# A change to a kernel

A Trainium2 kernel in raw Bass. Each change is traced through the code before it is run; then its result is given, and at the end why.

## The inputs

From the reference program:

~~~python
D_MODEL = 1024
BATCH = 1
SEQ = 256
DEPTH = 2
GRID_W = 64
CTX_LEN = 256
A_WIDTH = D_MODEL // 4
A_GROUPS = 4
A_GDIM = A_WIDTH // A_GROUPS
CHUNK = 128
B_HEAD_DIM = 64
B_HEADS = (D_MODEL // 2) // B_HEAD_DIM
B_KV_HEADS = B_HEADS // 4
B_WIDTH = B_HEADS * B_HEAD_DIM
WINDOW = 128
BLOCK = 128
C_V_DIM = 64
C_QK_DIM = C_V_DIM // 2
C_HEADS = (D_MODEL // 4) // C_V_DIM
C_WIDTH = C_HEADS * C_V_DIM
Q_BLOCK = 128
MIX_WIDTH = A_WIDTH + B_WIDTH + C_WIDTH
PROJ_SIZES = (2 * A_WIDTH, B_WIDTH, B_KV_HEADS * B_HEAD_DIM, B_KV_HEADS * B_HEAD_DIM,
              C_HEADS * 2 * C_QK_DIM, C_HEADS * 2 * C_QK_DIM, C_WIDTH)
PROJ_WIDTH = sum(PROJ_SIZES)
D_FF = 256 * ((8 * D_MODEL // 3 + 255) // 256)
CONV_W = 3
ROPE_BASE = 10000.0
EPS = 1e-6
N_MIXERS = 2
N_HEADS = 8
KV_HEADS = 2
GROUP = N_HEADS // KV_HEADS
HEAD_DIM = D_MODEL // N_HEADS
Q_DIM = N_HEADS * HEAD_DIM
KV_DIM = KV_HEADS * HEAD_DIM
AXIS_DIM = HEAD_DIM // 2
AXIS_PAIRS = AXIS_DIM // 2
D_FF_2 = 2816
def setup_inputs(seed=0):
    out = dict(first_inputs(seed))
    for name, value in second_inputs(seed + 1).items():
        if name != "x":
            out[name + "_2"] = value
    return out
def setup_inputs(seed=0):
    import zlib
    import numpy as np
    out = dict(_drawn_inputs(seed))
    spreads = {}
    factors = {'b_ada': 3.798,
     'norm1_g': 8.0,
     'norm2_g': 8.0,
     'a_bs': 8.0,
     'b_qnorm': 8.0,
     'b_knorm': 8.0,
     'b_sink': 8.0,
     'c_qnorm': 8.0,
     'c_knorm': 8.0,
     'c_lam': 8.0,
     'c_subln': 56.928,
     'conv_b': 8.0,
     'g_pre_mix_2': 3.428,
     'g_post_mix_2': 21.528,
     'g_post_ffn_2': 23.712,
     'g_q_2': 21.843,
     'g_k_2': 23.475,
     'b_pool_2': 64.0,
     'pool_scale_2': 29.264,
     'conv_b_2': 28.447,
     'b_mod_2': 3.312,
     'g_pre_ffn_2': 7.162}
    for name, (base, spread) in spreads.items():
        noise = np.random.default_rng([zlib.crc32(name.encode()), seed]).standard_normal(out[name].shape)
        drawn = base * np.exp(spread * noise) if base else spread * noise
        out[name] = __import__('jax').numpy.asarray(drawn.astype(out[name].dtype))
    for name, factor in factors.items():
        out[name] = (out[name] * factor).astype(out[name].dtype)
    return out
~~~

## The kernel

This version passes the check below. Parts that the changes do not touch are left out, as marked.

~~~python
import math
from contextlib import ExitStack
import numpy as np
import concourse.bass as bass
from concourse import mybir
F32, F32R, BF16 = mybir.dt.float32, mybir.dt.float32r, mybir.dt.bfloat16
ALU = mybir.AluOpType
ACT = mybir.ActivationFunctionType
AX = mybir.AxisListType
P = 128
D = 1024
KT = D // P
SEQ = 256
# ... lines 14 to 16 left out
NLAYER = 4
IS_L = [True, True, False, False]
TN = [512, 512, 512, 256]
TT = [512, 256, 256, 256]
LAM_INIT = [0.8 - 0.6 * math.exp(-0.3 * i) for i in range(2)]
NEG = -float(2 ** 100)
NPROJ = [16, 16, 12, 4]
NOUT = [8, 8, 8, 0]
NUP = 2 * FT
DOWN_KT = [6, 5, 6, 5]
NDOWN = 4 * KT
LAYER_BLOCKS = [NPROJ[l] + NOUT[l] + NUP + NDOWN for l in range(NLAYER)]
BASE = [sum(LAYER_BLOCKS[:l]) for l in range(NLAYER + 1)]
# ... lines 30 to 33 left out
LAYER_TILES = [TPROJ[l] + NOUT[l] + NUP + KT for l in range(NLAYER)]
TBASE = [sum(LAYER_TILES[:l]) for l in range(NLAYER + 1)]
# ... lines 36 to 43 left out
ROUNDS = [(0, "n1"), (0, "n2"), (1, "n1"), (1, "n2"), (2, "n1"), (2, "p1"), (2, "n2"), (2, "p2"),
          (3, "n1"), (3, "p1"), (3, "n2"), (3, "p2")]
ROUND = {k: i for i, k in enumerate(ROUNDS)}
# ... lines 47 to 58 left out
POST = {k: i for i, k in enumerate([r for r in ROUNDS if r[1][0] == "p"])}
# ... lines 60 to 74 left out
LT = {"c64": 0, "s64": 256, "c32": 512, "s32": 768, "perm64": 1024, "perm32": 1152, "mask0": 1280, "mask1": 1408}
# ... lines 76 to 88 left out
    col, at = {}, 0
# ... lines 90 to 98 left out
def build(nc, A):
    ctx = ExitStack()
    with ctx:
        origin = (nc.sbuf_base + 31) // 32 * 32
        top = [origin]
        def sb(name, shape, dt=F32, at=None):
            size = 4
            for s in shape[1:]:
                size *= s
            if dt == BF16:
                size //= 2
            if at is None:
                at = top[0]
                top[0] += (size + 31) // 32 * 32
            return nc.alloc_sbuf_tensor_at(name, shape, dt, offset=at)
        X = sb("X", [P, KT, 512])
        hhat = top[0]
        HH = sb("HH", [P, KT, 512], F32R)
        HL = sb("HL", [P, KT, 512], F32R)
# ... lines 118 to 124 left out
        SQ = sb("SQ", [P, 2, 512], at=yat)
        NT = sb("NT", [P, 2, 512], at=yat + 4096)
        ACC = sb("ACC", [P, 512], at=yat + 4096)
        NORM = {512: sb("NORM512", [P, 4, 512], at=yat), 256: sb("NORM256", [P, 4, 256], at=yat + 4096)}
# ... lines 129 to 133 left out
        DER = sb("DER", [P, 4, KT, 2])
# ... lines 135 to 139 left out
        w0 = top[0]
# ... lines 141 to 144 left out
        GW = {"A": GWA, "B": sb("GWB", [P, 4, 512], at=w0 + 69632)}
# ... lines 146 to 168 left out
        TAB = sb("TAB", [P, 1536], at=w0 + 77824)
        WST = sb("WST", [P, 4, P], at=w0 + 83968)
        BS = sb("BS", [P, 2, P], at=w0 + 86016)
        BFC = sb("BFC", [P, 3, P], BF16, at=w0 + 87040)
        SM = sb("SM", [P, 576], at=w0 + 87808)
        AVS = sb("AVS", [P, 4, 256], at=w0 + 65536)
        RE = sb("RE", [P, 2, 512], at=w0 + 43008 + 4096)
        SQK = sb("SQK", [P, 10, 512], at=w0)
        SV = sb("SV", [P, 4, 256], at=w0 + 51200)
        SOT = sb("SOT", [P, 2, 1024], at=w0 + 65536)
        YB = sb("YB", [P, KT, 256], at=w0 + 57344)
# ... lines 180 to 186 stand in the diff
            return ctx.enter_context(nc.semaphore(name))
        vec_in, cst_in, x_in, ctx2_in, lam_in = sem("vec_in"), sem("cst_in"), sem("x_in"), sem("ctx2_in"), sem("lam_in")
        tab_in = [sem(f"tab_in{l}") for l in range(NLAYER)]
        raw_ready = [sem(f"raw_ready{s}") for s in range(4)]
        hi_done, lo_done, blk_used, drained = sem("hi_done"), sem("lo_done"), sem("blk_used"), sem("drained")
        mw_ready = [sem(f"mw_ready{c}") for c in range(4)]
        gw_ready = {k: sem(f"gw_ready_{k}") for k in GW}
# ... lines 194 to 199 left out
        sq_ready, stat_mm, rs_ready, rr_ready, rb_ready = (sem("sq_ready"), sem("stat_mm"), sem("rs_ready"),
                                                           sem("rr_ready"), sem("rb_ready"))
        nt_ready, nh_ready, nl_ready, resid = sem("nt_ready"), sem("nh_ready"), sem("nl_ready"), sem("resid")
# ... lines 203 to 217 left out
        c_sq, av_sq, pooled, pool_hi, post_t = sem("c_sq"), sem("av_sq"), sem("pooled"), sem("pool_hi"), sem("post_t")
        def vec(l, name, k=0, n=1):
            c = VCOL[l, name] + k
            return VEC[:, c:c + n]
# ... lines 222 to 225 left out
        def mod(l, part, kt, cond=0):
            return MOD[:, 48 * l + 8 * part + kt, cond:cond + 1]
# ... lines 228 to 268 left out
        def slots(l):
            out, nq = [], TT[l] // P
            for j in range(8 * nq):
                qt, h, kind = j // 8, j % 8 // 2, "cb"[j % 2]
                S = dict(j=j, kind=kind, qt=qt, h=h, keys=(0, 512) if qt < 2 else (256, 512), u=2 * j, first=h == 0,
# ... lines 274 to 287 left out
        SLOTS = [slots(0), slots(1)]
# ... lines 289 to 340 left out
        LATE = [k for k in ROUNDS if k == (3, "p1") or not IS_L[k[0]] and k[1] == "n2" or k == (3, "n1")]
        EARLY = {ROUND[k]: n for n, k in enumerate([k for k in ROUNDS if k not in LATE])}
        def after_norm(key):
            l, which = key
# ... lines 345 to 350 left out
        def stats_done(r):
            return sum(1 if k in EARLY else 8 for k in range(r + 1))
# ... lines 353 to 357 left out
        def _(sp):
# ... lines 359 to 364 left out
            def load(n4, s, src, kts):
                if not (isinstance(n4, int) and n4 == 0):
                    sp.wait_ge(lo_done, 4 * n4 - 3 + s)
                sp.dma_start(RAW[s][:, 0:kts, :].rearrange("p a b -> p (a b)"), src).then_inc(raw_ready[s], 16)
            def stack(l, q):
                t = proj_tokens(l, L_QK[q])
                sp.wait_ge(qc_lo, 4 * l + q + 1)
                for r in range(4):
                    h, to = 2 * (q % 2) + r % 2, 32 * (r ^ 1)
                    pairs = [(SCKH[:, h], SCKH[:, h]), (SCKL[:, h], SCKL[:, h])] if q < 2 else [(SCQ[:, h], QCL[q])]
                    for a, b in pairs:
                        sp.dma_start(a[to:to + 32, 0:t].bitcast(F32), b[32 * r:32 * r + 32, 0:t].bitcast(F32)
                                     ).then_inc(stacked[q], 16)
            for l in range(NLAYER):
                if l < 3:
                    base = sum(NPROJ[:l])
                    if l == 0:
                        for c in range(4):
                            sp.dma_start(MW[:, 2 * c:2 * c + 2].rearrange("p a b c -> p (a b c)"),
                                         A["wmod0"][P * c:P * c + P, :]).then_inc(mw_ready[c], 16)
# ... lines 385 to 399 left out
                with sp.Fori(0, KT, 1) as m:
                    for s in range(4):
                        k0 = sum(DOWN_KT[:s])
                        load(DOWN0[l] // 4 + m, s,
                             A["wdn"][bass.ds((KT * l + m) * P, P), k0 * P:(k0 + DOWN_KT[s]) * P], DOWN_KT[s])
            for kt in range(KT):
                sp.wait_ge(resid, 8 * 3 + kt + 1)
                sp.dma_start(A["out"][:, 256 * kt:256 * kt + 256], X[:, kt, 0:256]).then_inc(stored, 16)
            sp.wait_ge(stored, 16 * KT)
        @block.gpsimd
        def _(gp):
            gp.dma_start(LP[:].rearrange("p a b c -> p (a b c)"), A["lam"]).then_inc(lam_in, 16)
            def unit(g, kt):
                u, row = unit_index(g, kt), (8 * (g - 1) + kt) * P
                if unit_before(u) is not None:
                    gp.wait_ge(gw_used, unit_before(u) + 1)
                gp.dma_start(GW[HOME[u]][:].rearrange("p a b -> p (a b)"), A["wmod1"][row:row + P, :]
                             ).then_inc(gw_ready[HOME[u]], 16)
            def fetch(g, n, to, ready):
                row = (8 * (g - 1) + n // 2) * P
                gp.dma_start(to.rearrange("p a b -> p (a b)"),
                             A["wmod1"][row:row + P, 1024 * (n % 2):1024 * (n % 2) + 1024]).then_inc(ready, 16)
            def tables(l):
                if l:
                    gp.wait_ge(blk_used, BASE[l])
                if IS_L[l]:
                    gp.dma_start(TAB[:], A["tab_l"]).then_inc(tab_in[l], 16)
                    gp.dma_start(WST[:].rearrange("p a b -> p (a b)"), A["ws"][P * l:P * l + P, :]).then_inc(
                        tab_in[l], 16)
                    gp.dma_start(BS[:].rearrange("p a b -> p (a b)"), A["bs"][P * l:P * l + P, :]).then_inc(
                        tab_in[l], 16)
# ... lines 431 to 437 stand in the diff
                c = 120 + col[qk_names[l][q]]
                k = total([9, 9, 10], l) + q
                gp.wait_ge(qrr, k + 1)
                if q >= 2:
                    gp.wait_ge(qrb, k - 1)
                gp.tensor_copy(RE[:, q % 2, 0:nt * P].rearrange("p (a b) -> p a b", b=P // nh),
                               SM[:, c:c + nt * nh].unsqueeze(2).broadcast_to((P, nt * nh, P // nh))
# ... lines 445 to 454 left out
            gp.wait_ge(cst_in, 32)
            gp.wait_ge(mw_ready[3], 16)
# ... lines 457 to 461 left out
            for kt in range(1, 8):
                gp.wait_ge(blk_used, OUT0[0] + kt)
                unit(3, kt)
            gp.wait_ge(blk_used, DOWN0[0])
            for n in range(32):
                if n >= 6:
                    gp.wait_ge(weighed_v, n - 5)
# ... lines 469 to 471 left out
            gp.wait_ge(weighed_v, 32)
            unit(6, 0)
            for kt in range(1, 5):
                gp.wait_ge(blk_used, OUT0[1] + kt)
                unit(6, kt)
            gp.wait_ge(blk_used, UP0[1] + 4)
            for kt in range(5, 8):
                unit(6, kt)
            gp.dma_start(X[:, :, 256:512], A["ctx2"].rearrange("p (k t) -> p k t", k=KT)).then_inc(ctx2_in, 16)
            gp.wait_ge(blk_used, DOWN0[1])
            for kt in range(7):
                gp.wait_ge(blk_used, DOWN0[1] + 4 * kt)
# ... lines 484 to 488 left out
            for kt in range(3, 8):
                gp.wait_ge(blk_used, OUT0[2] + kt - 2)
# ... lines 491 to 493 left out
            gp.wait_ge(blk_used, UP0[2] + 4)
            for kt in range(4, 8):
                unit(9, kt)
            gp.wait_ge(blk_used, DOWN0[2])
            for kt in range(8):
                gp.wait_ge(blk_used, DOWN0[2] + min(4 * kt, 24))
# ... lines 500 to 505 left out
        def _(act):
            act_f = nc.scalar.activation
            def hi_split(n4, s, kts):
                act.wait_ge(raw_ready[s], 16 * n4 + 16)
                if not (isinstance(n4, int) and n4 == 0):
                    act.wait_ge(blk_used, 4 * n4 - 3 + s)
                act_f(WH[s][:, 0:kts, :], RAW[s][:, 0:kts, :], ACT.Copy).then_inc(hi_done, 1)
            def ahead(n):
                if n + 4 < BASE[NLAYER]:
                    hi_split((n + 4) // 4, (n + 4) % 4, block_kts(n + 4))
            def row_out(g):
# ... lines 517 to 523 left out
                    act.wait_ge(sel_done, g)
                act_f(ROW[:], GB[:], ACT.Copy).then_inc(gb_ev, 1)
            def first_squares(kt):
                if kt == 0:
                    act.wait_ge(x_in, 32)
                if kt > 2:
                    act.wait_ge(acc_done, kt - 2)
                act_f(SQ[:, kt % 2, :] if kt else ACC[:], X[:, kt, :], ACT.Square).then_inc(acc_sq, 1)
# ... lines 532 to 545 stand in the diff
                nt = (TN[l] if which == "n1" else TT[l]) // P
                act.wait_ge(stat_mm, stats_done(r))
                if r:
                    act.wait_ge(rr_ready, r)
                act_f(RS[:, 0:nt], STAT[:, 0:nt], ACT.Sqrt, scale=1.0 / D, bias=epsc).then_inc(rs_ready, 1)
            def norm_hi(key):
                l, which = key
                t = TN[l] if which == "n1" else TT[l]
                part = 0 if which == "n1" else 3
                base = norm_count[ROUND[key]]
                if key == (1, "n1"):
                    row_out(4)
                elif key == (2, "n1"):
                    act.wait_ge(gw_used, unit_index(7, 3) + 1)
# ... lines 560 to 573 stand in the diff
                            row_out(TURNED[key])
                if key != (0, "n1"):
                    roots(key)
                if key[1][0] == "n":
                    norm_hi(key)
                for n in after_norm(key):
                    ahead(n - 4)
            def warm(func):
                act_f(WARM[:, warmed[0]:warmed[0] + 1], epsc, func)
                warmed[0] += 1
            def tile_squares(l, which, m, a, bank):
# ... lines 585 to 588 left out
                if not first and (EARLY[r] or not isinstance(m, int) or m > 2):
                    act.wait_ge(acc_done, 7 * EARLY[r] + m - 2)
                out = ACC[:, 0:t] if first else SQ[:, a, 0:t]
                if not IS_L[l]:
                    act_f(out, bank[:, 0:t], ACT.Square).then_inc(acc_sq, 1)
                    return
                act.wait_ge(drained, (TOUT0[l] if which == "out" else TDOWN0[l]) + m + 1)
                if isinstance(m, int):
                    act_f(out, X[:, m, 0:t], ACT.Square).then_inc(acc_sq, 1)
                else:
                    act_f(SQ[:, a:a + 1, 0:t], X[:, bass.ds(m, 1), 0:t], ACT.Square).then_inc(acc_sq, 1)
            warmed = [0]
            def proj(l):
                col, _, _ = scols[l]
                nq = total([9, 9, 10], l)
                part = PART0[l]
                for i in range(NSLOT[l]):
                    q = i - QS[l]
                    if IS_L[l] and 0 <= q - 4 < 4:
                        k, t = q - 4, proj_tokens(l, L_QK[q - 4])
                        act.wait_ge(qnorm, nq + k + 1)
                        for h in range(2 * (k % 2), 2 * (k % 2) + 2):
                            act_f((SCKH if k < 2 else SCQ)[:, h, 0:t], QC[k][:, 0:t], ACT.Copy).then_inc(qc_hi, 1)
                    if IS_L[l] and q == 2:
                        act.wait_ge(av_sq, 2 * l + 2)
                        act_f(SM[:, 104:104 + TT[l] // 32], SM[:, 240:240 + TT[l] // 32], ACT.Sqrt, scale=1.0 / 64,
                              bias=epsc).then_inc(av_rs, 1)
                    if i < TPROJ[l] - IS_L[l]:
# ... lines 617 to 619 left out
                        if T["last"]:
                            act.wait_ge(blk_used, n + T["blocks"])
                        else:
                            part += 1
                            act.wait_ge(tile_mm, part)
                        if name in qk_names[l]:
                            if nq + q >= 2:
                                act.wait_ge(qstat, nq + q - 1)
                            act_f(SQ[:, q % 2, 0:t], bank[:, 0:t], ACT.Square).then_inc(qsq, 1)
                            act_f(qk_tile(l, q)[:, 0:t], bank[:, 0:t], ACT.Copy, scale=vec(l, qk_kind(l, name)[3])
                                  ).then_inc(drained, 1)
                        elif name[:2] == "au":
                            act_f(AU[:, int(name[2]), 0:t], bank[:, 0:t], ACT.Gelu_apprx_tanh).then_inc(drained, 1)
                        else:
                            to = {"bv": VV, "av0": AV, "v0": SV}[name]
                            nqs, w = len(T["qs"]), P * T["blocks"]
                            act_f(to[:, T["qs"][0]:T["qs"][0] + nqs, :],
                                  bank[:, 0:nqs * w].rearrange("p (a b) -> p a b", b=w),
                                  ACT.Gelu_apprx_tanh if name == "av0" else ACT.Copy).then_inc(drained, 1)
                    root, _ = lagged(l, i)
                    if root is not None:
# ... lines 641 to 644 left out
                        act_f(SM[:, c:c + w], STAT[:, c:c + w], ACT.Sqrt, scale=1.0 / {"b": 64, "c": 32, "s": P}[kind],
                              bias=epsc).then_inc(qrs, 1)
# ... lines 647 to 653 left out
                    if IS_L[l] and i == 5:
                        act.wait_ge(tab_in[l], 48)
                        for k in range(3):
                            src = ident if k == 0 else TAB[:, LT[f"mask{k - 1}"]:LT[f"mask{k - 1}"] + P]
# ... lines 658 to 664 left out
            def weave(l):
                S, nq = SLOTS[l], TT[l] // P
                ub, ib = total(NUNIT, l), total(NITEM, l)
                def exps(s):
                    nk = s["keys"][1] - s["keys"][0]
                    for m in range(2):
# ... lines 671 to 675 left out
                        act_f(PB[:, u % 4, 0:nk], SB[u % 4][:, 0:nk], ACT.Exp, bias=SM[:, 320 + s["at"] + m:321 + s["at"] + m],
                              scale=-1.0, accum_out=SM[:, 384 + s["at"] + m:385 + s["at"] + m]).then_inc(p_done, 1)
# ... lines 678 to 684 left out
                def mean_roots():
                    act.wait_ge(c_sq, total([4, 2], l) + nq)
                    act_f(SM[:, 544:544 + 4 * nq], SM[:, 528:528 + 4 * nq], ACT.Sqrt, scale=1.0 / 64,
                          bias=epsc).then_inc(c_rs, 1)
                def mix_hi(j):
                    out, src = mix_out(l, j, HH)
# ... lines 691 to 753 left out
            def w_up(l):
                t = TT[l]
                def body(i, last):
                    for j in range(2):
# ... lines 758 to 772 left out
                        if IS_L[l]:
# ... lines 774 to 777 left out
                            act_f(yv, banks[s0 + 1][:, 0:t], ACT.Identity, scale=v_w, bias=cbv).then_inc(affine, 1)
# ... lines 779 to 781 left out
                        else:
                            act.wait_ge(drained, TUP0[l] + 4 * i + s0 + 2)
                        mid = MIDH[t][:, pair, :] if isinstance(i, int) else MIDH[t][:, bass.ds(pair, 1), :]
                        act_f(mid, yv if isinstance(i, int) else Y[:, 2 * j + 1:2 * j + 2, 0:t], ACT.Copy).then_inc(
# ... lines 786 to 790 left out
            def w_down(l):
                def body(i, last):
                    if last:
                        warm(ACT.Sqrt)
                    for a in range(2):
                        for s in range(4):
                            n4 = DOWN0[l] // 4 + 2 * i + a
                            act.wait_ge(blk_used, 4 * n4 + s + 1)
                            if s == 3 and not IS_L[l]:
# ... lines 800 to 802 left out
                                src = banks[a][:, 0:256] if isinstance(i, int) else \
# ... lines 804 to 806 left out
                                act_f(yb, src, ACT.Copy, scale=gate).then_inc(drained, 1)
# ... lines 808 to 819 left out
            act_f(CV[:, 0:4 * KT], CV[:, 0:4 * KT], ACT.Silu).then_inc(cv_ready, 1)
            for l in range(2):
                act.wait_ge(lam_dots, l + 1)
                act_f(LAM[:, l, 0:2], LAM[:, l, 0:2], ACT.Exp).then_inc(lam_exp, 1)
# ... lines 824 to 828 left out
            for l in range(NLAYER):
                norm((l, "n1"))
                if l == 0:
                    for s in (1, 2, 3):
                        hi_split(0, s, 8)
                if l < 3:
                    proj(l)
                    weave(l) if IS_L[l] else attention(l)
                    w_out(l)
                else:
                    act.wait_ge(gw_used, unit_index(10, 3) + 1)
# ... lines 840 to 846 stand in the diff
                norm((l, "n2"))
                if l == 0:
                    row_out(3)
                w_up(l)
                w_down(l)
                if not IS_L[l]:
                    norm((l, "p2"))
        @block.vector
        def _(dve):
            v = nc.vector
            links = [0]
            def link(ins):
                ins.then_inc(chain, 1)
                links[0] += 1
                dve.wait_ge(chain, links[0])
            def lo_split(n4, s, kts):
                dve.wait_ge(hi_done, 4 * n4 + s + 1)
                v.tensor_tensor(WL[s][:, 0:kts, :], RAW[s][:, 0:kts, :], WH[s][:, 0:kts, :].bitcast(F32),
                                ALU.subtract).then_inc(lo_done, 1)
            def ahead(n):
                if n + 4 < BASE[NLAYER]:
                    lo_split((n + 4) // 4, (n + 4) % 4, block_kts(n + 4))
            def mod_apply(g, second):
# ... lines 870 to 873 left out
                v.tensor_tensor(m, m, t, ALU.add).then_inc(mod_add, 1)
                dve.wait_ge(mod_add, g + 1)
            def derive(l, slot):
# ... lines 877 to 885 left out
                link(ins)
            def roots(r, nt):
                dve.wait_ge(rs_ready, r + 1)
                v.reciprocal(RR[:, 0:nt], RS[:, 0:nt]).then_inc(rr_ready, 1)
                dve.wait_ge(rb_ready, r + 1)
            def norm(key):
                l, which = key
                t = TN[l] if which == "n1" else TT[l]
                r = ROUND[key]
                if key in TURNED:
# ... lines 896 to 903 stand in the diff
                        if c >= 2:
                            dve.wait_ge(resid, base + 2 * c - 2)
                        out = NORM[256][:, 2 * (c % 2):2 * (c % 2) + 2, :]
                        if key == (3, "p1"):
                            for e in range(2):
                                ins = v.scalar_tensor_tensor(out=out[:, e, :], in0=YB[:, 2 * c + e, :],
                                                             scalar=DER[:, 2, 2 * c + e, 0:1], in1=RB[:, 0:256],
                                                             op0=ALU.mult, op1=ALU.mult)
                        else:
                            ins = v.tensor_tensor(out, YB[:, 2 * c:2 * c + 2, :],
                                                  RB[:, 0:256].unsqueeze(1).broadcast_to((P, 2, 256)), ALU.mult)
                        ins.then_inc(post_t, 1)
                    def add_back(c):
                        dve.wait_ge(post_t, base // 2 + c + 1)
                        x = X[:, 2 * c:2 * c + 2, 0:256]
                        v.tensor_tensor(x, x, NORM[256][:, 2 * (c % 2):2 * (c % 2) + 2, :], ALU.add).then_inc(resid, 2)
# ... lines 920 to 923 left out
                    add_back(3)
                    for n in after_norm(key):
                        ahead(n - 4)
                    return
                slot, part = (0, 0) if which == "n1" else (1, 3)
                base = norm_count[r]
                def lo(kt):
# ... lines 931 to 938 stand in the diff
                                                     scalar=mod(l, part, kt, s), in1=HH[:, kt, cols].bitcast(F32),
                                                     op0=ALU.add, op1=ALU.subtract)
# ... lines 941 to 947 stand in the diff
                                                     scalar=DER[:, slot, kt, s:s + 1], in1=RB[:, cols],
                                                     op0=ALU.mult, op1=ALU.mult)
                    ins.then_inc(nt_ready, 1)
                    if kt >= 2:
                        lo(kt - 2)
                lo(KT - 2)
                lo(KT - 1)
                for n in after_norm(key):
                    ahead(n - 4)
            def proj(l):
# ... lines 958 to 960 left out
                def v_squares():
                    n = TT[l] // P
                    dve.wait_ge(drained, TBASE[l] + QS[l])
                    v.tensor_tensor(AVS[:, 0:n, :], AV[:, 0:n, :], AV[:, 0:n, :], ALU.mult).then_inc(av_sq, 1)
                    dve.wait_ge(av_sq, 2 * l + 1)
                    v.tensor_reduce(SM[:, 240:240 + 4 * n], AVS[:, 0:n, :].rearrange("p a (g c) -> p (a g) c", c=64),
                                    AX.X, ALU.add).then_inc(av_sq, 1)
                def v_means():
# ... lines 969 to 972 left out
                    v.tensor_tensor(o, o, SM[:, 224:224 + 4 * n].unsqueeze(2).broadcast_to((P, 4 * n, 64)),
                                    ALU.mult).then_inc(vn_ready, 1)
                def gated(b):
# ... lines 976 to 981 left out
                    v.tensor_tensor(AU[:, b, 0:t], AU[:, b, 0:t], NT[:, b, 0:t], ALU.mult).then_inc(amul, 1)
                def rope(q):
# ... lines 984 to 989 left out
                    v.tensor_tensor(x, x, NT[:, q % 2, 0:256], ALU.add).then_inc(qrope, 1)
                for i in range(NSLOT[l]):
# ... lines 992 to 1000 left out
                    if norm_q is not None:
# ... lines 1002 to 1005 left out
                        v.tensor_tensor(x, x, RB[:, 0:nt * P], ALU.mult).then_inc(qnorm, 1)
                    if root is not None:
                        if root == 0:
                            dve.wait_ge(tab_in[l], 48 if IS_L[l] else 16)
# ... lines 1010 to 1024 left out
            def weave(l):
                S, nq = SLOTS[l], TT[l] // P
# ... lines 1027 to 1095 left out
                def mix_lo(j):
                    out, src = mix_out(l, j, HL)
                    hi = mix_out(l, j, HH)[0].bitcast(F32)
# ... lines 1099 to 1186 left out
            def w_up(l):
# ... lines 1188 to 1191 left out
                def body(i, last):
                    for j in range(2):
# ... lines 1194 to 1201 left out
                        def taps(which):
                            y, b = seg(Y[:, 2 * j + which, 0:t]), seg(banks[s0 + which][:, 0:t])
                            per = 2 if IS_L[l] else 1
                            dve.wait_ge(affine, affine_base(l) + per * pair + which + 1)
                            v.scalar_tensor_tensor(out=y[:, :, 1:256], in0=b[:, :, 0:255], scalar=w(0, which),
                                                   in1=y[:, :, 1:256], op0=ALU.mult, op1=ALU.add).then_inc(tap0, 1)
                            dve.wait_ge(tap0, affine_base(l) + per * pair + which + 1)
                            v.scalar_tensor_tensor(out=y[:, :, 0:255], in0=b[:, :, 1:256], scalar=w(2, which),
                                                   in1=y[:, :, 0:255], op0=ALU.mult, op1=ALU.add).then_inc(drained, 1)
# ... lines 1211 to 1213 left out
                        if IS_L[l]:
                            taps(1)
                            dve.wait_ge(silu_done, pg + 1)
                            dve.wait_ge(drained, TUP0[l] + 4 * i + s0 + 2)
                            v.tensor_tensor(yv, yv, yg, ALU.mult).then_inc(prod, 1)
                        else:
                            dve.wait_ge(silu_done, pg + 1)
                            dve.wait_ge(blk_used, 4 * n4 + s0 + 2)
                            v.tensor_tensor(yv, banks[s0 + 1][:, 0:t], yg, ALU.mult).then_inc(drained, 1)
                        lo_split(n4 + 1, s0 + 1, DOWN_KT[s0 + 1] if last else 8)
                        dve.wait_ge(mid_hi, pg + 1)
                        if isinstance(i, int):
                            v.tensor_tensor(MIDL[t][:, pair, :], yv, MIDH[t][:, pair, :].bitcast(F32),
                                            ALU.subtract).then_inc(mid_lo, 1)
                        else:
                            v.tensor_tensor(MIDL[t][:, bass.ds(pair, 1), :], Y[:, 2 * j + 1:2 * j + 2, 0:t],
                                            MIDH[t][:, bass.ds(pair, 1), :].bitcast(F32),
                                            ALU.subtract).then_inc(mid_lo, 1)
                loop(dve, FT // 2, body)
            def weigh(n):
# ... lines 1234 to 1237 left out
                if n % 16 < 2:
                    v.tensor_scalar(acc, WINV[n % 6][:], c, None, ALU.mult).then_inc(weighed_v, 1)
                else:
                    dve.wait_ge(weighed_v, n - 1)
                    v.scalar_tensor_tensor(out=acc, in0=WINV[n % 6][:], scalar=c, in1=acc, op0=ALU.mult,
                                           op1=ALU.add).then_inc(weighed_v, 1)
            def w_down(l):
                def body(i, last):
                    for a in range(2):
                        for s in range(4):
                            n4 = DOWN0[l] // 4 + 2 * i + a
                            if s == 3 and IS_L[l]:
                                dve.wait_ge(blk_used, 4 * n4 + s + 1)
# ... lines 1251 to 1260 left out
                            if s == 0 and not (isinstance(i, int) and i == 0):
                                accumulate(l, "down", 2 * i + a - 1, 1 - a)
                            if l < 3 and a == 1 and s == 0 and isinstance(i, int) and i == 0:
                                mod_apply((3, 6, 9)[l], int(l > 0))
                if l == 0:
                    for i in range(KT // 2):
                        body(i, i == KT // 2 - 1)
# ... lines 1268 to 1312 stand in the diff
            for l in range(2):
                dve.wait_ge(lam_exp, l + 1)
                link(v.tensor_tensor(LAM[:, l, 2:3], LAM[:, l, 1:2], LAM[:, l, 0:1], ALU.subtract))
                link(v.tensor_scalar(LAM[:, l, 2:3], LAM[:, l, 2:3], -LAM_INIT[l], None, ALU.add))
                v.tensor_scalar(SK[:, l, :], vec(l, "sink", 0, 8), -1.0, None, ALU.mult)
                v.tensor_scalar(vec(l, "bq"), vec(l, "bq"), -SCALE["b"], None, ALU.mult)
                v.tensor_scalar(vec(l, "cq"), vec(l, "cq"), -SCALE["c"], None, ALU.mult)
                v.tensor_scalar(LAM[:, l, 3:4], vec(l, "subln"), 1.0 - LAM_INIT[l], None, ALU.mult).then_inc(
                    lam_ready, 1)
            link(v.tensor_scalar(vec(2, "gq"), vec(2, "gq"), -SCALE["s"], None, ALU.mult))
# ... lines 1323 to 1329 left out
            for l in range(NLAYER):
                if l:
                    derive(l, 0)
                norm((l, "n1"))
                if l == 0:
                    for s in (1, 2, 3):
                        lo_split(0, s, 8)
                if l < 3:
# ... lines 1338 to 1345 stand in the diff
                w_up(l)
                w_down(l)
                if not IS_L[l]:
                    norm((l, "p2"))
        @block.tensor
        def _(pe):
            mm = nc.tensor.matmul
            def products(s, kts, bank, t, k0=0, H=HH, L=HL, first=True, stop=True, w0=0, ready=None, ks=None):
# ... lines 1354 to 1402 left out
            def acc_sum(r, t):
                pe.wait_ge(acc_done, 7 * EARLY[r] + 7)
                for q in range(t // P):
                    ins = mm(STAT[:, q:q + 1], ACC[:, P * q:P * q + P], cst("ones"), start=True, stop=True)
                ins.then_inc(stat_mm, 1)
            def norm_sum(r, kt, a, t, first, at=0):
                late = 8 * sum(k not in EARLY for k in range(r))
                pe.wait_ge(sq_ready, late + kt + 1)
                for q in range(t // P):
                    ins = mm(STAT[:, q:q + 1], SQ[:, a, at + P * q:at + P * q + P], cst("ones"), start=first and q == 0,
                             stop=True, skip_group_check=True)
                ins.then_inc(stat_mm, 1)
            def norm_sums(key):
                l, which = key
                r = ROUND[key]
                nt = (TN[l] if which == "n1" else TT[l]) // P
# ... lines 1419 to 1425 stand in the diff
                if key in FILL_ROOT:
                    fill(*FILL_ROOT[key])
                pe.wait_ge(rr_ready, r + 1)
                for q in range(nt):
                    ins = nc.tensor.transpose(RB[:, P * q:P * q + P], RR[:, q:q + 1].broadcast_to((P, P)), ident)
                ins.then_inc(rb_ready, 1)
                if key in FILL_SPREAD:
                    fill(*FILL_SPREAD[key])
                if key == (1, "n1"):
# ... lines 1435 to 1439 left out
            def proj(l):
                names = qk_names[l]
                base = norm_count[ROUND[l, "n1"]]
                col, _, _ = scols[l]
                nq = total([9, 9, 10], l)
                def sums(q):
                    kind, nh, nt, _ = qk_kind(l, names[q])
                    pe.wait_ge(qsq, nq + q + 1)
                    if nq + q:
                        pe.wait_ge(qrs, nq + q)
                    w = {"b": cst("blk64", 0, 2), "c": cst("blk32", 0, 4), "s": cst("ones")}[kind]
                    for t in range(nt):
                        c = col[names[q]] + nh * t
                        ins = mm(STAT[:, c:c + nh], SQ[:, q % 2, P * t:P * t + P], w, start=True, stop=True)
                    ins.then_inc(qstat, 1)
# ... lines 1455 to 1461 left out
                def rotate(q):
                    kind = qk_kind(l, names[q])[0]
                    c = {"b": LT["perm64"], "c": LT["perm32"], "s": ST["perm128"]}[kind]
                    pe.wait_ge(drained, TBASE[l] + QS[l] + q + 1)
# ... lines 1466 to 1523 left out
            def weave(l):
                S, nq = SLOTS[l], TT[l] // P
# ... lines 1526 to 1672 left out
            def w_out(l):
# ... lines 1674 to 1678 left out
                for m in range(8):
                    n = OUT0[l] + m
                    pe.wait_ge(lo_done, n + 1)
                    if m >= 4:
                        pe.wait_ge(drained, TOUT0[l] + m - 3)
                    products(n % 4, 8, banks[OUT_BANKS[l][m % 4]], TT[l], first=m >= len(begun),
                             ks=begun[m] if m < len(begun) else None).then_inc(blk_used, 1)
# ... lines 1686 to 1690 left out
            def w_up(l):
                t = TT[l]
                def body(i, last):
                    n4 = UP0[l] // 4 + i
                    for s in range(4):
                        pe.wait_ge(lo_done, 4 * n4 + s + 1)
                        pe.wait_ge(drained, TUP0[l] + 4 * i + s - 3)
                        products(s, 8, banks[s], t, ready=(nl_ready, nbase) if s == 0 else None).then_inc(blk_used, 1)
                nbase = norm_count[ROUND[l, "n2"]]
# ... lines 1700 to 1702 left out
            def w_down(l):
                t = TT[l]
                def body(i, last):
                    for a in range(2):
                        n4 = DOWN0[l] // 4 + 2 * i + a
                        pe.wait_ge(drained, TDOWN0[l] + 2 * i + a - 1)
                        for s in range(4):
                            pe.wait_ge(lo_done, 4 * n4 + s + 1)
                            k0 = sum(DOWN_KT[:s])
                            products(s, DOWN_KT[s], banks[a], t, k0=k0, H=MIDH[t], L=MIDL[t], first=s == 0,
                                     stop=s == 3, ready=(mid_lo, 2 + FT * l + k0) if isinstance(i, int) and i == 0
                                     and a == 0 else None).then_inc(blk_used, 1)
# ... lines 1715 to 1731 left out
            for l in range(NLAYER):
# ... lines 1733 to 1738 left out
                else:
                    base = norm_count[ROUND[3, "n1"]]
                    for b in range(4):
                        pe.wait_ge(lo_done, BASE[3] + b + 1)
                        pe.wait_ge(nl_ready, base + 2 * b + 2)
                        for e in range(2):
                            o = 2 * b + e
                            if o >= 4:
# ... lines 1747 to 1752 stand in the diff
                w_up(l)
                w_down(l)
                if not IS_L[l]:
                    norm_sums((l, "p2"))
def _constants():
    c = np.zeros((P, NCST), np.float32)
    c[:, CCOL["ident"]:CCOL["ident"] + P] = np.eye(P)
    c[:, CCOL["ones"]] = 1
# ... lines 1761 to 1771 left out
def _rope(d):
    n = d // 4
    inv = (np.float32(10000.0) ** (-np.arange(n, dtype=np.float32) / np.float32(n))).astype(np.float32)
# ... lines 1775 to 1777 left out
    for p in range(P):
        a, part, j = (p % d) // (2 * n), (p % (2 * n)) // n, p % n
# ... lines 1780 to 1791 left out
def _layout(i):
# ... lines 1793 to 1806 left out
    at = {"au": 0, "av": 256, "bq": 512, "bk": 1024, "bv": 1152, "cq": 1280, "ck": 1536, "cv": 1792}
# ... lines 1808 to 1843 left out
    t["vec"] = f(np.concatenate(v, axis=1))
    t["lam"] = f(np.broadcast_to(i["c_lam"].reshape(1, 256), (P, 256)))
    c64, s64, p64 = _rope(64)
    c32, s32, p32 = _rope(32)
    q, k = np.arange(P)[:, None], np.arange(P)[None, :]
    m0 = np.where(k > q, -NEG, 0).astype(np.float32)
    m1 = np.where(k < q, -NEG, 0).astype(np.float32)
    t["tab_l"] = f(np.concatenate([c64, s64, c32, s32, p64, p32, m0, m1], axis=1))
    t["tab_s"] = f(np.concatenate(_rope(128), axis=1))
# ... lines 1853 to 1861 stand in the diff
    from concourse.bass_utils import run_bass_kernel_spmd
    nc = bacc.Bacc("TRN2", target_bir_lowering=False, num_devices=1)
    arrays, aps = {}, {}
    for name, a in _layout(inputs).items():
        arrays[f"in_{name}"] = a
        aps[name] = nc.dram_tensor(f"in_{name}", a.shape, mybir.dt.from_np(a.dtype), kind="ExternalInput").ap()
    aps["out"] = nc.dram_tensor("out_x", (P, KT * SEQ), F32, kind="ExternalOutput").ap()
# ... lines 1869 to 1872 left out
~~~

## The check

Each version is built for the chip and then run in the instruction-level simulator with its race detector on. The run must end, and the outputs must be finite and agree with the reference within bounds. A version can fail by a data race, a semaphore race, a deadlock, NaN or inf, wrong values, a read of memory that it has not written, or a refusal by the build. The simulator fills memory that was never written with NaN and refuses most reads of bytes that still belong to an earlier tile.

## Change 1, to the kernel above

~~~diff
--- before.py
+++ after.py
@@ -180,7 +180,7 @@
         PADW = 16 + 256
         HG = sb("HG", [P, KT, 256], at=w0)
         PW = [sb(f"PW{k}", [P, KT, PADW], at=w0 + 8192 + k * KT * PADW * 4) for k in range(3)]
-        CNT = sb("CNT", [P, 4, 256], at=w0 + 36864)
+        EDGE = sb("EDGE", [P, 4, 2, 8], at=w0 + 36864)
         banks = [ctx.enter_context(nc.psum_tensor(f"B{i}", [P, 512], F32)) for i in range(8)]
         GB, MODP, STAT, RB = banks[4], banks[5], banks[6], banks[7]
         def sem(name):
@@ -431,7 +431,7 @@
                 elif l == 2:
                     gp.dma_start(TAB[:, 0:640], A["tab_s"]).then_inc(tab_in[l], 16)
                 else:
-                    gp.dma_start(CNT[:].rearrange("p a b -> p (a b)"), A["cnt"]).then_inc(tab_in[l], 16)
+                    gp.dma_start(EDGE[:].rearrange("p a b c -> p (a b c)"), A["edge"]).then_inc(tab_in[l], 16)
             def spread(l, q):
                 col, _, _ = scols[l]
                 _, nh, nt, _ = qk_kind(l, qk_names[l][q])
@@ -532,14 +532,21 @@
             def late_squares(key, c):
                 l, which = key
                 r = ROUND[key]
-                if which[0] == "p":
-                    act.wait_ge(drained, TBASE[l] + 2 * c + 2)
-                else:
-                    act.wait_ge(resid, 8 * (POST[l - 1, "p2"] if which == "n1" else POST[l, "p1"]) + 2 * c + 2)
+                act.wait_ge(resid, 8 * (POST[l - 1, "p2"] if which == "n1" else POST[l, "p1"]) + 2 * c + 2)
                 if c >= 2:
                     act.wait_ge(stat_mm, stats_done(r) - 10 + 2 * c)
-                src = YB[:, 2 * c:2 * c + 2, :] if which[0] == "p" else X[:, 2 * c:2 * c + 2, 0:256]
-                act_f(SQ[:, c % 2, :].rearrange("p (a b) -> p a b", b=256), src, ACT.Square).then_inc(sq_ready, 2)
+                act_f(SQ[:, c % 2, :].rearrange("p (a b) -> p a b", b=256), X[:, 2 * c:2 * c + 2, 0:256], ACT.Square).then_inc(sq_ready, 2)
+            def pool_out(g):
+                done = stats_done(ROUND[3, "p1"]) - 8
+                act.wait_ge(blk_used, BASE[3] + g + 1)
+                for o in (2 * g, 2 * g + 1):
+                    if o >= 4:
+                        act.wait_ge(stat_mm, done + o - 3)
+                    act_f(SQ[:, o // 2 % 2, 256 * (o % 2):256 * (o % 2) + 256], banks[o % 4][:, 0:256], ACT.Square,
+                          scale=vec(3, "pscale", o), bias=vec(3, "bpool", o)).then_inc(sq_ready, 1)
+                for o in (2 * g, 2 * g + 1) if g < 3 else ():
+                    act_f(YB[:, o, :], banks[o % 4][:, 0:256], ACT.Identity, scale=vec(3, "pscale", o),
+                          bias=vec(3, "bpool", o)).then_inc(drained, 1)
             def roots(key):
                 l, which = key
                 r = ROUND[key]
@@ -560,14 +567,12 @@
                 for kt in range(KT):
                     act.wait_ge(nt_ready, base + kt + 1)
                     for s in range(segs[t]):
-                        if key == (3, "n1"):
-                            act_f(PW[0][:, kt, 8:264], NORM[t][:, kt % 4, :], ACT.Identity, bias=mod(l, part, kt, 0))
-                        out = HG[:, kt, :] if key == (3, "n1") else HH[:, kt, 256 * s:256 * s + 256]
+                        out = PW[0][:, kt, 8:264] if key == (3, "n1") else HH[:, kt, 256 * s:256 * s + 256]
                         ins = act_f(out, NORM[t][:, kt % 4, 256 * s:256 * s + 256],
                                     ACT.Identity, bias=mod(l, part, kt, s))
                     ins.then_inc(nh_ready, 1)
             def norm(key):
-                if key in LATE:
+                if key in LATE and key != (3, "p1"):
                     for c in range(KT // 2):
                         late_squares(key, c)
                         if c == 2 and key in TURNED:
@@ -840,7 +845,12 @@
                     for g in range(4):
                         act.wait_ge(pooled, g + 1)
                         act_f(HH[:, 2 * g:2 * g + 2, 0:256], HG[:, 2 * g:2 * g + 2, :], ACT.Copy).then_inc(pool_hi, 1)
-                    for b in range(4):
+                        if g:
+                            pool_out(g - 1)
+                        if g > 1:
+                            ahead(BASE[3] + g - 2)
+                    pool_out(3)
+                    for b in (2, 3):
                         ahead(BASE[3] + b)
                 if not IS_L[l]:
                     norm((l, "p1"))
@@ -896,8 +906,14 @@
                     mod_apply(TURNED[key], 1)
                     for slot in {(2, "n2"): (1, 3), (3, "n1"): (2,), (3, "n2"): (1, 3)}[key]:
                         derive(l, slot)
+                if key == (3, "n1"):
+                    v.memset(PW[0][:, :, 0:8], 0.0)
+                    link(v.memset(PW[0][:, :, 264:272], 0.0))
                 if r:
                     roots(r, t // P)
+                if key == (3, "n1"):
+                    pool()
+                    return
                 if which[0] == "p":
                     base = 8 * POST[key]
                     def post(c):
@@ -931,8 +947,6 @@
                     dve.wait_ge(nh_ready, base + kt + 1)
                     if key == (1, "n1") and kt == 0:
                         dve.wait_ge(wsum_mm, 2)
-                    if key == (3, "n1"):
-                        return
                     for s in range(segs[t]):
                         cols = slice(256 * s, 256 * s + 256)
                         ins = v.scalar_tensor_tensor(out=HL[:, kt, cols], in0=NORM[t][:, kt % 4, cols],
@@ -941,7 +955,7 @@
                     ins.then_inc(nl_ready, 1)
                 for kt in range(KT):
                     if kt >= 4:
-                        dve.wait_ge(nh_ready if key == (3, "n1") else nl_ready, base + kt - 3)
+                        dve.wait_ge(nl_ready, base + kt - 3)
                     for s in range(segs[t]):
                         cols = slice(256 * s, 256 * s + 256)
                         ins = v.scalar_tensor_tensor(out=NORM[t][:, kt % 4, cols], in0=X[:, kt, cols],
@@ -1268,45 +1282,61 @@
                 else:
                     loop(dve, KT // 2, body, peel=True)
                 accumulate(l, "down", 7, 1)
-            def pool(l):
+            def pool():
                 nbase = norm_count[ROUND[3, "n1"]]
+                H = PW[0]
+                def scaled(kt):
+                    if kt >= 4:
+                        dve.wait_ge(nh_ready, nbase + kt - 3)
+                    v.scalar_tensor_tensor(out=NORM[256][:, kt % 4, :], in0=X[:, kt, 0:256], scalar=DER[:, 0, kt, 0:1],
+                                           in1=RB[:, 0:256], op0=ALU.mult, op1=ALU.mult).then_inc(nt_ready, 1)
+                def sums(g):
+                    k = slice(2 * g, 2 * g + 2)
+                    dve.wait_ge(nh_ready, nbase + 2 * g + 2)
+                    a, lo, hi = H, 1, PADW
+                    link(v.tensor_tensor(PW[1][:, k, 1:PADW], H[:, k, 0:PADW - 1], H[:, k, 1:PADW], ALU.add))
+                    for n in range(g):
+                        a, b, h = PW[1 + n % 2], PW[2 - n % 2], 1 << n
+                        lo, hi = lo + h, hi - h
+                        link(v.tensor_tensor(b[:, k, lo:hi], a[:, k, lo - h:hi - h], a[:, k, lo + h:hi + h], ALU.add))
+                def less_token(g):
+                    k, h, S = slice(2 * g, 2 * g + 2), 1 << g, PW[1 + g % 2]
+                    for side, c in ((0, 8), (1, 264 - h)):
+                        link(v.tensor_tensor(S[:, k, c:c + h], S[:, k, c:c + h],
+                                             EDGE[:, g, side:side + 1, 0:h].broadcast_to((P, 2, h)), ALU.mult))
+                    v.scalar_tensor_tensor(out=HG[:, k, :], in0=S[:, k, 8:264], scalar=0.5 / h, in1=H[:, k, 8:264],
+                                           op0=ALU.mult, op1=ALU.subtract).then_inc(pooled, 1)
                 def pool_lo(g):
                     dve.wait_ge(pool_hi, g + 1)
                     v.tensor_tensor(HL[:, 2 * g:2 * g + 2, 0:256], HG[:, 2 * g:2 * g + 2, :],
                                     HH[:, 2 * g:2 * g + 2, 0:256].bitcast(F32), ALU.subtract).then_inc(nl_ready, 2)
-                v.memset(PW[0][:, :, 0:8], 0.0)
-                link(v.memset(PW[0][:, :, 264:272], 0.0))
-                dve.wait_ge(nh_ready, nbase + 8)
+                for kt in range(6):
+                    scaled(kt)
                 dve.wait_ge(tab_in[3], 16)
-                order = [(0, 1, 0), (1, 2, 1), (2, 0, 2), (0, 1, 4)]
-                lo_, hi_ = 0, PADW
-                for g, (a, b, h) in enumerate(order):
-                    k0 = 2 * g
-                    if h == 0:
-                        lo_, hi_ = 1, PADW
-                        left, right = PW[a][:, k0:, 0:PADW - 1], PW[a][:, k0:, 1:PADW]
-                    else:
-                        lo_, hi_ = lo_ + h, hi_ - h
-                        left, right = PW[a][:, k0:, lo_ - h:hi_ - h], PW[a][:, k0:, lo_ + h:hi_ + h]
-                    link(v.tensor_tensor(PW[b][:, k0:, lo_:hi_], left, right, ALU.add))
-                    s = PW[b][:, k0:k0 + 2, 8:264]
-                    link(v.tensor_tensor(s, s, CNT[:, g, :].unsqueeze(1).broadcast_to((P, 2, 256)), ALU.mult))
-                    v.tensor_tensor(HG[:, k0:k0 + 2, :], s, HG[:, k0:k0 + 2, :], ALU.subtract).then_inc(pooled, 1)
-                    if g:
-                        pool_lo(g - 1)
+                sums(0)
+                scaled(6)
+                scaled(7)
+                less_token(0)
+                for g in range(1, 4):
+                    sums(g)
+                    pool_lo(g - 1)
+                    less_token(g)
+                ahead(BASE[3])
                 pool_lo(3)
-                for o in range(KT):
-                    dve.wait_ge(blk_used, BASE[3] + o // 2 + 1)
-                    v.tensor_scalar(YB[:, o, :], banks[o % 4][:, 0:256], vec(3, "bpool", o), vec(3, "pscale", o),
-                                    ALU.add, ALU.mult).then_inc(drained, 1)
-                    if o % 2:
-                        ahead(BASE[3] + o // 2)
+                ahead(BASE[3] + 1)
+                for o in (6, 7):
+                    dve.wait_ge(sq_ready, 8 * sum(k not in EARLY for k in range(ROUND[3, "p1"])) + o + 1)
+                    v.tensor_scalar(YB[:, o, :], banks[o % 4][:, 0:256], vec(3, "pscale", o), vec(3, "bpool", o),
+                                    ALU.mult, ALU.add).then_inc(drained, 1)
+                for b in (2, 3):
+                    ahead(BASE[3] + b)
             v.memset(CV[:, 4 * KT:], 0.0).then_inc(cv_ready, 1)
             for k in range(2):
                 v.memset(LAM[:, 0, k:k + 1], 0.0).then_inc(mid_lo, 1)
             dve.wait_ge(mid_lo, 2)
             dve.wait_ge(lam_in, 16)
             dve.wait_ge(vec_in, 32)
+            v.tensor_tensor(vec(3, "bpool", 0, KT), vec(3, "bpool", 0, KT), vec(3, "pscale", 0, KT), ALU.mult)
             link(v.tensor_tensor(LPM[:], LP[:, :, 0:4:2, :], LP[:, :, 1:4:2, :], ALU.mult))
             for l in range(2):
                 v.tensor_reduce(LAM[:, l, 0:2], LPM[:, l], AX.X, ALU.add).then_inc(lam_dots, 1)
@@ -1338,8 +1368,6 @@
                     proj(l)
                     weave(l) if IS_L[l] else attention(l)
                     w_out(l)
-                else:
-                    pool(l)
                 if not IS_L[l]:
                     norm((l, "p1"))
                 norm((l, "n2"))
@@ -1419,7 +1447,7 @@
                 if r == 0:
                     acc_sum(r, 512)
                 elif key in LATE:
-                    for kt in range(KT):
+                    for kt in range(6 if key == (3, "p1") else 0, KT):
                         if kt == 6 and key in TURNED:
                             mod_turn(TURNED[key])
                         norm_sum(r, kt, kt // 2 % 2, 256, kt == 0, 256 * (kt % 2))
@@ -1747,6 +1775,8 @@
                                 pe.wait_ge(drained, TBASE[3] + o - 3)
                             ins = products(b, 2, banks[o % 4], 256, k0=2 * b, w0=2 * e)
                         ins.then_inc(blk_used, 1)
+                        for kt in (2 * b - 2, 2 * b - 1) if b else ():
+                            norm_sum(ROUND[3, "p1"], kt, kt // 2 % 2, 256, kt == 0, 256 * (kt % 2))
                 if not IS_L[l]:
                     norm_sums((l, "p1"))
                 norm_sums((l, "n2"))
@@ -1853,9 +1883,12 @@
     t["ws"] = f(i["a_ws"].transpose(0, 3, 1, 2).reshape(2 * P, 4 * P))
     t["bs"] = f(np.repeat(i["a_bs"].reshape(2, 2, 2, P), 64, axis=2).transpose(0, 2, 1, 3).reshape(2 * P, 2 * P))
     tt = np.arange(SEQ)
-    cnt = [np.minimum(tt + w // 2, SEQ) - np.maximum(tt - w // 2, 0) for w in (2, 4, 8, 16)]
-    inv = (1.0 / np.stack(cnt)).astype(np.float32).reshape(1, -1)
-    t["cnt"] = f(np.broadcast_to(inv, (P, 4 * SEQ)))
+    edge = np.ones((4, 2, 8), np.float32)
+    for g in range(4):
+        h = 1 << g
+        cnt = (np.minimum(tt + h, SEQ) - np.maximum(tt - h, 0)).astype(np.float32)
+        edge[g, 0, 0:h], edge[g, 1, 0:h] = 2 * h / cnt[0:h], 2 * h / cnt[SEQ - h:]
+    t["edge"] = f(np.broadcast_to(edge.reshape(1, -1), (P, 64)))
     return t
 def kernel(**inputs):
     import concourse.bacc as bacc
~~~

### Trace

1. Hunks in order.
- `CNT` [P,4,256] becomes `EDGE` [P,4,2,8] at `w0 + 36864`, still loaded on `tab_in[3]`.
- ScalarE `late_squares` loses its "p" branch. New `pool_out(g)` squares `banks[o % 4]` into `SQ` (`sq_ready`) and, for g < 3, writes `YB` (`drained`).
- `norm_hi((3,"n1"))` writes only `PW[0][:, kt, 8:264]`.
- ScalarE `norm` skips `late_squares` for (3,"p1").
- The ScalarE layer-3 loop interleaves `pool_out` and `ahead`.
- VectorE `norm`: the pad memsets move in, `pool()` is called after `roots`, and two (3,"n1") cases go.
- `pool()` is rewritten with `scaled`, `sums`, `less_token`, and a drain for o = 6, 7.
- A start-up multiply `bpool *= pscale` is added.
- PE: `norm_sum` kt 0..5 of (3,"p1") moves into the pool loop.
- The host builds `edge`.

2. Window arithmetic. `sums(g)` first writes `PW[1]` columns 1..271 as H[i-1]+H[i]. For g = 3, n = 0 gives PW[1]→PW[2] on 2..270, n = 1 gives PW[2]→PW[1] on 4..268, and n = 2 gives PW[1]→PW[2] on 8..264 (lo 8, hi 265, reading 4..260 and 12..268, all written). The result lies in `PW[1 + g % 2]`: PW1, PW2, PW1, PW2, matching `S`. The window is [i-h, i+h), width 2h. The count is short for t < h and for t > 256-h, both inside the edge columns `8:8+h` and `264-h:264`. `2*h/cnt` times `0.5/h` is 1/cnt. `PW[0]` is now never overwritten, so `H[:, k, 8:264]` is still the token. `EDGE` is 256 bytes at 36864, above the PW end of 8192 + 3·8704 = 34304. The arithmetic agrees.

3. Bias. The old drain computed (x+b)·s. The new one computes x·s + b', with b' = b·s written once at start-up. That multiply has no `then_inc`, but the next instruction is `link`ed, and the Trainium skill, PSUM — Partial Sum Buffer, gives VectorE's queue as strict FIFO. The ScalarE readers sit behind `blk_used` of layer 3, far down the chain. Values and order hold.

4. Pad memsets. They now run before `roots` of (3,"n1") and overwrite bytes at `w0 + 8192` onward, an overlay region. VectorE has already passed `norm((2,"p2"))`, which follows layer 2's down matmuls through `drained` and the statistics. The other tenants of that range are in left-out lines. `link` orders the pads before `sums(0)`.

5. `NORM` against `SQ`. `NORM[256]` occupies `yat + 4096` to `yat + 8192` and `SQ` occupies `yat` to `yat + 4096`, so they are disjoint. `scaled(4)` waits `nh_ready >= nbase+1`, and `scaled(7)` waits nbase+4, the readers of slots 0 and 3. `sums(3)` waits nbase+8. `nt_ready` still gains 8, and `nl_ready` gains 4·2.

6. Deadlock check. ScalarE runs: copy g0; copy g1, `pool_out(0)`; copy g2, `pool_out(1)`, `ahead(B)`; copy g3, `pool_out(2)`, `ahead(B+1)`; `pool_out(3)`, with B = `BASE[3]`. `pool_out(0)` needs `blk_used` B+1, so PE b = 0, so `pool_lo(0)`, which VectorE issues in trip g = 1 after `pool_hi` 1. `pool_out(2)` needs PE b = 2, which waits `drained` T+1 and T+2 from `pool_out(0)`, T = `TBASE[3]`. It also needs `stat_mm` done+1 and done+2, issued after b = 1 on `sq_ready` late+1, late+2. `pool_out(3)` needs done+3 and done+4, issued after b = 2. VectorE `ahead(B)` waits `hi_done` B+5 from ScalarE's g = 2 trip, which needs only `pool_lo(1)`. The `lo_done` for b ≤ 3 predates the loop. No cycle forms.

7. `SQ` reuse. o = 4 writes `SQ[:, 0, 0:256]`, last read by `norm_sum` kt 0 (done+1), and o = 7 writes `SQ[:, 1, 256:512]`, read by kt 3 (done+4). The waits `done + o - 3` match. `norm_sum` now interleaves with matmuls into banks 0..3, while `STAT` is bank 6, so the written bits there are untouched. `STAT` is overwritten only after the (3,"n1") root, which precedes `norm_hi` on ScalarE and so `nh_ready`, `pooled` and `nl_ready`.

8. PSUM banks. Could ScalarE and VectorE meet on banks 2 and 3? VectorE o = 6 reads bank 2 after `sq_ready` late+7, the completion of ScalarE's square of bank 2; o = 7 reads bank 3 after late+8. While VectorE reads bank 2, ScalarE has at most bank 3 left to read in `pool_out(3)`. PE rewrites bank o%4 after `drained` T+o-3, which comes from the Identity that follows the square on ScalarE. This place is closed by the `sq_ready` wait.

9. `drained` now has two incrementing engines in this stretch. ScalarE gives T+1..T+6, VectorE T+7 and T+8. ScalarE's T+5 and T+6 precede the square of o = 6 on its queue, and VectorE increments only after waiting on that square's `sq_ready`. The increments therefore come in one order. PE `w_up(3)` at i = 0 waits `TUP0[3] + s - 3`, which is T+5..T+8 with 8 pool tiles, naming o = 4..7 in banks 0..3. Each value has a single source.

10. Waits lost with the "p" branch: `act.wait_ge(drained, TBASE[l] + 2*c + 2)`. In the old code this sat before the squares of `YB`, so `sq_ready`, `stat_mm`, `rs_ready`, `rr_ready` and `rb_ready` carried the `YB` writes to VectorE's `post`, which reads `YB[:, 2*c+e, :]`. The new chain is checked per writer. `YB[0..5]` are ScalarE writes issued before the square of o = 6, whose `sq_ready` VectorE waits on, so they are covered. `YB[6]` and `YB[7]` are VectorE writes whose own increments are `drained` T+7 and T+8. The squares now read PSUM, so `sq_ready`, `stat_mm` and `rs_ready` no longer carry these writes.

11. Does anything order VectorE's `YB[6..7]` writes before `post(3)` on VectorE? Between them stand `ahead(B+2)` and `ahead(B+3)` waiting `hi_done`, `roots` waiting `rs_ready` and `rb_ready`, and `post`/`add_back` waiting `resid` and `post_t`. None names `drained`, and the printed lines of `post(c)` begin at `if c >= 2` with only `resid`. The Trainium skill, VectorE: DVE Perf Modes, warns that a same-engine read after write needs a semaphore, though an intervening operation removed the stale read in its measurements. Here the `reciprocal` follows the writes on the FIFO queue and increments `rr_ready`, PE waits on it and increments `rb_ready`, and VectorE waits on that before `post(0)`. `post(3)` also waits `resid` from a later VectorE instruction. A completion of a later instruction in the in-order queue is thus waited on before the read, which closes the question.

12. `HG` was previously filled by ScalarE; now `less_token` writes it first, and both readers follow `pooled` or `pool_hi`. `less_token(0)` reads `PW[1]` after the `link` in `sums(0)`, and `EDGE` after `tab_in[3]` 16. Square with pointer `scale` and `bias` on a PSUM input, one PSUM input on the VectorE drain, and two fp32 pointer scalars are legal operands.

13. Weighing. Arithmetic, counts, bank hand-over and semaphore order all close on printed lines. The riskiest new accesses are VectorE's reads of banks 2 and 3 with the shared `drained` count, closed by `dve.wait_ge(sq_ready, ... + o + 1)`, and the `YB[6..7]` read, closed by the `rb_ready` wait in `roots`. The remaining exposure is the earlier memset into the overlay. The version is forecast to pass.

Verdict before the run: it passes the check (chance of passing: 66 in 100).

### Result

The version passed the check. It also gave the right result on a Trainium2 chip.

## Why change 1 passed

A near version failed with a data race:

~~~text
PsumBankConflict: PSUM bank conflict (core 0): Activation READ(B2) and the earlier DVE READ(B2) both use PSUM bank 2, partitions 0-31, and nothing orders them: the earlier instruction is DVE instruction #1494 and engine Activation is only synchronized with DVE instructions through #1492.
[cut]
~~~

From that version to this one:

~~~diff
--- before.py
+++ after.py
@@ -1326,5 +1326,5 @@
                 ahead(BASE[3] + 1)
                 for o in (6, 7):
-                    dve.wait_ge(blk_used, BASE[3] + 4)
+                    dve.wait_ge(sq_ready, 8 * sum(k not in EARLY for k in range(ROUND[3, "p1"])) + o + 1)
                     v.tensor_scalar(YB[:, o, :], banks[o % 4][:, 0:256], vec(3, "pscale", o), vec(3, "bpool", o),
                                     ALU.mult, ALU.add).then_inc(drained, 1)
~~~

The weakest place is the last pool pair, where two engines now read the same PSUM banks. ScalarE's `pool_out(3)` squares `banks[o % 4]` for o = 6, 7, and VectorE's drain reads the same banks 2 and 3 into `YB`. The Trainium skill, PSUM — Partial Sum Buffer, states the rule: two engines on one bank × quadrant at once collide, reads against reads included. The message applies the same rule, so the two agree.

The near version waited `dve.wait_ge(blk_used, BASE[3] + 4)`, the same value that `pool_out(3)` waits on through `BASE[3] + g + 1`. Both readers were ordered after the matmuls, but not against each other. The message names Activation READ(B2) and DVE READ(B2), likely the Square and the `tensor_scalar` for o = 6. Before the change a `blk_used` wait sufficed, because VectorE alone drained these banks and ScalarE squared `YB`.

The passing line waits on `sq_ready` at the round's base plus `o + 1`, which is 7 for bank 2 and 8 for bank 3, raised by each Square itself. The `if g < 3` keeps ScalarE from reading either bank again. The wait also carries the matmuls' completion, since the Squares follow ScalarE's own `blk_used` wait.

The trace in hindsight. Step 8 decided it by closing banks 2 and 3 on the `sq_ready` wait, the line the near version lacked.

Step 6 is false in "needs only `pool_lo(1)`". ScalarE's g = 2 trip first waits `pooled` 3, raised by `less_token(2)`. That call also precedes VectorE's `ahead(BASE[3])`, so the no-cycle finding stands.

Step 4 is false in "The other tenants of that range are in left-out lines": `SQK`, 20480 bytes at `w0`, is printed and covers all of `PW[0]`; any further tenants do stand in left-out lines. Step 9 took `TUP0[3]` as T+8 from unprinted definitions, so "all close on printed lines" in step 13 claims too much. The pass settles the memset doubt of steps 4 and 13 and the `YB[6..7]` read of step 11 for the checker.

To carry over. When a change gives a PSUM bank × quadrant a second reading engine, check that one reader is ordered after the other reader's completion, directly or through other engines' waits; two waits on the same matmul semaphore alone leave the reads unordered.
